# A change to a kernel

A Trainium2 kernel in raw Bass. Each change is traced through the code before it is run; then its result is given, and at the end why.

## The inputs

From the reference program:

~~~python
D_MODEL = 1024
BATCH = 1
SEQ = 512
DEPTH = 2
HEAD_DIM = 64
MOBA_HEADS = 8
SB_HEADS = 8
MOBA_WIDTH = MOBA_HEADS * HEAD_DIM
SB_WIDTH = SB_HEADS * HEAD_DIM
ATTN_IN = 3 * (MOBA_WIDTH + SB_WIDTH)
ATTN_OUT = MOBA_WIDTH + SB_WIDTH
MOBA_BLOCK = 256
MOBA_TOPK = 3
MOBA_Q_CHUNK = 32
SB_Q_BLOCK = 128
ROPE_THETA = 500000.0
ROPE_DIMS = HEAD_DIM // 4
GDN_HEADS = 8
GDN_HEAD_DIM = 128
GDN_WIDTH = GDN_HEADS * GDN_HEAD_DIM
GDN_IN = 4 * GDN_WIDTH + 2 * GDN_HEADS
GDN_CONV = 4
GDN_CHUNK = 64
FFN_HIDDEN = -(-8 * D_MODEL // (3 * 256)) * 256
N_EVEN = (DEPTH + 1) // 2
N_ODD = DEPTH // 2
EPS = 1e-6
GRID_W = 64
CTX_LEN = 256
N_GROUPS = 4
GROUP_W = D_MODEL // N_GROUPS
A_HEADS = GROUP_W // HEAD_DIM
A_KV_HEADS = A_HEADS // 2
A_WINDOW = 128
BLK = 128
CONV_CH = GROUP_W
CONV_K = 31
C_HEADS = GROUP_W // HEAD_DIM
C_QK_DIM = HEAD_DIM // 2
C_V_DIM = HEAD_DIM
D_HEADS = GROUP_W // HEAD_DIM
NA_KH = 8
NA_KW = 16
FFN_HIDDEN_2 = -(-8 * D_MODEL // (3 * 256)) * 256
def setup_inputs(seed=0):
    out = dict(first_inputs(seed))
    for name, value in second_inputs(seed + 1).items():
        if name != "x":
            out[name + "_2"] = value
    return out
def setup_inputs(seed=0):
    import zlib
    import numpy as np
    out = dict(_drawn_inputs(seed))
    spreads = {}
    factors = {'norm_mix_g': 2.925,
     'gdn_norm_g': 5.172,
     'attn_sink_2': 8.0,
     'conv_b_2': 8.0,
     'conv_ln_g_2': 3.568,
     'conv_ln_b_2': 21.39,
     'diff_lq1_2': 8.0,
     'diff_lk1_2': 8.0,
     'diff_lq2_2': 8.0,
     'diff_lk2_2': 8.0,
     'diff_subln_g_2': 4.237,
     'na_rpb_2': 44.154,
     'norm_ffn_g': 3.169}
    for name, (base, spread) in spreads.items():
        noise = np.random.default_rng([zlib.crc32(name.encode()), seed]).standard_normal(out[name].shape)
        drawn = base * np.exp(spread * noise) if base else spread * noise
        out[name] = jnp.asarray(drawn.astype(out[name].dtype))
    for name, factor in factors.items():
        out[name] = (out[name] * factor).astype(out[name].dtype)
    return out
~~~

## The kernel

This version passes the check below. Parts that the changes do not touch are left out, as marked.

~~~python
from contextlib import ExitStack
import numpy as np
import concourse.bass as bass
from concourse import mybir
F32 = mybir.dt.float32
F32R = mybir.dt.float32r
I32 = mybir.dt.int32
ALU = mybir.AluOpType
ACT = mybir.ActivationFunctionType
AX_X = mybir.AxisListType.X
P = 128
D = 1024
DC = D // P
T = 512
TC = 256
TA = T + TC
NT = T // P
# ... lines 18 to 22 left out
SLOTS = 4
TILE = DC * 256
UP = FC // 2
DOWN = UP * P
# ... lines 27 to 51 left out
def linear_plan():
    plan = []
    for layer in range(4):
# ... lines 55 to 60 left out
        for s, _, _ in passes(layer):
            for half in range(2):
                up, down = f"up{layer}{s}{half}", f"down{layer}{s}{half}"
# ... lines 64 to 72 left out
def build_program(nc, w_tiles, d_tiles, xT, ctxT, positions, consts, params, rope_tables, outT):
    COUNT = {step[0]: step[2] for step in linear_plan()}
    G0, E0, at, read = {}, {}, 0, 8
    FROM = {}
    seen = {"w": 0, "d": 0}
    for name, kind, n, filled, _, again in linear_plan():
        G0[name], FROM[name] = at, FROM[again] if again else seen[kind]
        E0[name] = read
# ... lines 81 to 83 left out
    ctx = ExitStack()
    with ctx:
        def sb(name, shape, dt=F32):
            return ctx.enter_context(nc.sbuf_tensor(name, shape, dt))
        def sem(name):
            return ctx.enter_context(nc.semaphore(name))
        ring = sb("ring", [P, SLOTS, TILE])
        X = sb("X", [P, DC, TA])
        CN = sb("CN", [P, CONST_W])
        PR = sb("PR", [P, PARAM_W])
        MOD = sb("MOD", [P, 2, 48, 2])
# ... lines 95 to 98 left out
        with ExitStack() as mixer:
            def part(name, shape, dt=F32):
                return mixer.enter_context(nc.sbuf_tensor(name, shape, dt))
            BIG = part("BIG", [P, 32 * T])
            WORK = part("WORK", [P, 9216])
            H = part("H", [P, DC, TA])
            part("END", [P, 1152])
# ... lines 106 to 111 stand in the diff
            NORMED = part("NORMED", [P, DC, T], F32)
            NORM_SQ = part("NORM_SQ", [P, 2, T], F32)
            NORM_RSTD = part("NORM_RSTD", [P, T], F32)
            part("HIDDEN_REST", [P, (2 * UP - 11) * T])
# ... lines 116 to 118 left out
            with ExitStack() as units:
                units.enter_context(nc.sbuf_tensor("UNIT_GAP", [P, 2 * TILE], F32R))
                U_HI = units.enter_context(nc.sbuf_tensor("U_HI", [P, 2, TILE // 2], F32R))
                U_LO = units.enter_context(nc.sbuf_tensor("U_LO", [P, 2, TILE // 2], F32R))
            W_HI, W_LO = part("W_HI", [P, 2, TILE]), part("W_LO", [P, 2, TILE])
            H_HI, H_LO = part("H_HI", [P, DC, T]), part("H_LO", [P, DC, T])
        PS = ctx.enter_context(nc.psum_tensor("PS", [P, 4096], F32))
# ... lines 126 to 136 left out
        tile_done = sem("tile_done")
        evac_done = sem("evac_done")
# ... lines 139 to 144 left out
        def sig(name):
            if name not in scratch:
                scratch[name] = sem(name)
            return scratch[name]
        class Chain:
            def __init__(self, eng, s):
                self.eng, self.s, self.n = eng, s, 0
            def __call__(self, ins):
                ins.then_inc(self.s, 1)
                self.n = self.n + 1
                self.eng.wait_ge(self.s, self.n)
        def over_tiles(eng, n, body, chain=None):
            rounds = n // SLOTS
            if rounds > 1:
                base, per = (chain.n, body.steps * SLOTS) if chain else (0, 0)
                with eng.Fori(0, rounds) as i:
                    if chain:
                        chain.n = i * per + base
                    for u in range(SLOTS):
                        body(i * SLOTS + u, u, i)
                if chain:
                    chain.n = base + per * rounds
            else:
                for i in range(rounds):
                    for u in range(SLOTS):
                        body(i * SLOTS + u, u, i)
            for u in range(n - rounds * SLOTS):
                body(rounds * SLOTS + u, u, rounds)
        def over_pairs(eng, n, first, second, chain=None, steps=0):
# ... lines 174 to 182 left out
        class Phase:
            def __init__(self):
                self.n = 0
            def end(self, eng):
                self.n += 1
                eng.drain().then_inc(phase_done, 1)
                eng.wait_ge(phase_done, 4 * self.n)
        BASE = {}
        def base(who, name, count):
            key = (who, name)
            at = BASE.get(key, 0)
            BASE[key] = at + count
            return at
        SEG1 = [(0, T)]
# ... lines 197 to 201 left out
        def pe_feature_tiles(pe, name, src, segs, n, first=0, chunks=2, nb=None):
            e0 = E0[name] + first
            nb = nb or 4 // len(segs)
            W = 4096 // nb
            def body(t, u, i):
                slot = wait_tile(pe, name, u + first, i)
                pe.wait_ge(evac_done, t + (e0 - nb + 1))
                buf = (u + first) % nb
                for j in range(chunks):
                    for s, (c0, w) in enumerate(segs):
                        o = buf * W + j * W // 2 + s * 512
                        for k in range(DC):
                            mm = pe.matmul(PS[:, o:o + w], ring[:, slot, k * 256 + j * P:k * 256 + (j + 1) * P],
                                           src[:, k, c0:c0 + w], start=k == 0, stop=k == DC - 1)
                mm.then_inc(tile_done, 1)
            over_tiles(pe, n, body)
        def act_copy_tiles(act, name, dst, segs, n, first=0, chunks=2, nb=None):
            g0 = G0[name] + first
            nb = nb or 4 // len(segs)
            W = 4096 // nb
            width = sum(w for _, w in segs)
            def body(t, u, i):
                act.wait_ge(tile_done, t + (g0 + 1))
                buf = (u + first) % nb
                act.activation(dst[:, bass.ds((t + first) * 2, chunks), 0:width],
                               PS[:, buf * W:buf * W + W].rearrange("p (j c) -> p j c", j=2)[:, 0:chunks, 0:width],
                               ACT.Copy).then_inc(evac_done, 1)
            over_tiles(act, n, body)
        def pe_token_tiles(pe, name, tokens, n, first, cols=256, nb=4):
            e0 = E0[name] + first
            W = 4096 // nb
            for t in range(n):
                slot = wait_tile(pe, name, first + t, 0)
                pe.wait_ge(evac_done, e0 + t - nb + 1)
                o = (first + t) % nb * W
                for a in range(tokens // P):
                    for k in range(DC):
                        mm = pe.matmul(PS[:, o + a * 256:o + a * 256 + cols], H[:, k, a * P:(a + 1) * P],
                                       ring[:, slot, k * 256:k * 256 + cols], start=k == 0, stop=k == DC - 1)
                mm.then_inc(tile_done, 1)
        def act_token_tiles(act, name, dst, tokens, n, first, cols=256, nb=4, col0=0):
            g0 = G0[name] + first
            W = 4096 // nb
            A = tokens // P
            for t in range(n):
                act.wait_ge(tile_done, g0 + t + 1)
                o = (first + t) % nb * W
# ... lines 249 to 274 stand in the diff
        NEXT = {}
        for _layer in range(4):
            for _s, _, _ in passes(_layer):
                _names = [f"{_kind}{_layer}{_s}{_half}" for _half in range(2) for _kind in ("up", "down")]
                NEXT.update(zip(_names, _names[1:]))
        def side(name):
            return COUNT[name] > OWN[name]
        def parts_of(name):
            return DOWN if name.startswith("down") else TILE
        def round_tile(act, name, u, i, m, used=None):
            g = G0[name] + u
            apart = 2 if side(name) else 1
            b = (SPLIT[name] + (u // apart if not isinstance(m, int) else m)) % 2
            act.wait_ge(tile_loaded[g % SLOTS], (i + g // SLOTS + 1) * 16)
            act.wait_ge(tile_done, used if used else i * SLOTS + (g - 2 * apart + 1))
            w = parts_of(name)
            act.activation(W_HI[:, b, 0:w], ring[:, g % SLOTS, 0:w], ACT.Copy).then_inc(sig("tile_rounded"), 1)
        def takes_rest(name):
            return "vector" if name[-2] == "1" else "gpsimd"
        def rest_tile(eng, name, u, i, m, used=None):
            g = G0[name] + u
            apart = 2 if side(name) else 1
            b = (SPLIT[name] + (u // apart if not isinstance(m, int) else m)) % 2
            eng.wait_ge(sig("tile_rounded"), m + (SPLIT[name] + 1))
            w = parts_of(name)
            eng.tensor_tensor(W_LO[:, b, 0:w], ring[:, g % SLOTS, 0:w], W_HI[:, b, 0:w].bitcast(F32),
                              ALU.subtract).then_inc(sig("tile_split"), 1)
        def over_own(eng, name, body, between=None, chain=None, steps=0):
            pairs = side(name)
            n = OWN[name]
            per = 2 if pairs else SLOTS
            apart = SLOTS // per
            rounds = (n - 1) // per
            base = chain.n if chain else 0
            def step(m, v, i):
# ... lines 310 to 320 stand in the diff
                step(m, m, 0)
        def next_own(eng, name, split, m, u, i):
            if split is rest_tile and takes_rest(name) == "gpsimd" and eng is not nc.gpsimd:
                return
            n = OWN[name]
            if not isinstance(m, int) or m < n - 1:
                split(eng, name, u + (2 if side(name) else 1), i, m + 1)
            elif name in NEXT:
                split(eng, NEXT[name], 0, 0, 0, G0[name] + (2 if side(name) else 1) * (n - 2) + 1)
        def pe_three(pe, o, w, hi, lo, x_hi, x_lo, n, wait=None):
            for k in range(n):
                if wait:
                    wait(k)
                pe.matmul(PS[:, o:o + w], hi(k), x_hi(k), start=k == 0, stop=False)
                pe.matmul(PS[:, o:o + w], hi(k), x_lo(k), start=False, stop=False)
                mm = pe.matmul(PS[:, o:o + w], lo(k), x_hi(k), start=False, stop=k == n - 1)
            return mm
# ... lines 338 to 343 stand in the diff
            def product(m, u, i):
                v = u // (2 if side(name) else 1)
                b = (SPLIT[name] + v) % 2
                pe.wait_ge(sig("tile_split"), m + (SPLIT[name] + 1))
                pe.wait_ge(evac_done, m + (e0 - 1))
                for j in range(2):
                    col = lambda k: slice(k * 256 + j * P, k * 256 + (j + 1) * P)
                    mm = pe_three(pe, (v % 2) * 1024 + j * 512, w, lambda k: W_HI[:, b, col(k)], lambda k: W_LO[:, b, col(k)],
                                  lambda k: H_HI[:, k, 0:w], lambda k: H_LO[:, k, 0:w], DC, normed if j == 0 else None)
                mm.then_inc(tile_done, 1)
            if side(name):
                half = int(name[-1])
                with pe.Fori(0, UP // 2) as i:
                    for v in range(2):
                        product(i * 2 + v, 2 * v, i)
                        pe_ada_tile(pe, layer + 1, i * 2 + (half * (UP + 1) + v), v)
                product(UP - 1, 2 * (UP - 1), 0)
                pe_ada_tile(pe, layer + 1, half * (UP + 1) + UP - 1, 0)
            else:
                over_own(pe, name, product)
        def act_up(act, name, w):
            g0, e0 = G0[name], E0[name]
            apart = 2 if side(name) else 1
            def body(m, u, i):
                v = u // apart % 2
                next_own(act, name, round_tile, m, u, i)
                act.wait_ge(tile_done, i * SLOTS + (g0 + u + 1))
                act.wait_ge(evac_done, m + (e0 - 1))
                act.activation(GATED[:, v, 0:w], PS[:, v * 1024:v * 1024 + w], ACT.Silu).then_inc(sig("gate_silu"), 1)
                act.wait_ge(evac_done, m + (e0 + 1))
                act.activation(HID_HI[:, bass.ds(m, 1), 0:w], HIDDEN[:, v:v + 1, 0:w], ACT.Copy).then_inc(sig("hidden_rounded"), 1)
            over_own(act, name, body)
        def dve_up(dve, layer, name, w, chain):
# ... lines 377 to 379 left out
            def body(m, u, i):
                v = u // apart % 2
                next_own(dve, name, rest_tile, m, u, i)
                dve.wait_ge(sig("gate_silu"), m + (b + 1))
                dve.tensor_tensor(HIDDEN[:, v, 0:w], GATED[:, v, 0:w], PS[:, v * 1024 + 512:v * 1024 + 512 + w],
                                  ALU.mult).then_inc(evac_done, 1)
                dve.wait_ge(sig("hidden_rounded"), m + (b2 + 1))
                dve.tensor_tensor(HID_LO[:, bass.ds(m, 1), 0:w], HIDDEN[:, v:v + 1, 0:w],
                                  HID_HI[:, bass.ds(m, 1), 0:w].bitcast(F32), ALU.subtract).then_inc(sig("hidden_split"), 1)
            over_own(dve, name, body,
                     lambda m, u, i: dve_ada_tile(dve, layer + 1, name, u, i, (u // 2) % 2, chain), chain,
                     ada_steps(layer + 1) if side(name) else 0)
        def pe_down(pe, layer, name, w):
            e0 = E0[name]
# ... lines 394 to 397 left out
            def product(m, u, i):
                b, o = (SPLIT[name] + u) % 2, 2048 + (u % 2) * 512
                pe.wait_ge(sig("tile_split"), m + (SPLIT[name] + 1))
                pe.wait_ge(evac_done, m + (e0 - 1))
                col = lambda k: slice(k * P, (k + 1) * P)
                pe_three(pe, o, w, lambda k: W_HI[:, b, col(k)], lambda k: W_LO[:, b, col(k)],
                         lambda k: HID_HI[:, k, 0:w], lambda k: HID_LO[:, k, 0:w], UP, wait_hidden).then_inc(tile_done, 1)
            over_own(pe, name, product)
            if "after_" + name in G0:
                pe_ada_tile(pe, layer + 1, int(name[-1]) * (UP + 1) + UP, 1)
# ... lines 408 to 414 stand in the diff
            after = "after_" + name
            def body(m, u, i):
                next_own(dve, name, rest_tile, m, u, i)
                if after in G0 and isinstance(m, int) and m == DC - 1:
                    dve_ada_tile(dve, layer + 1, after, 0, 0, 1, chain)
                dve.wait_ge(tile_done, i * SLOTS + (g0 + u + 1))
                o = 2048 + (u % 2) * 512
                dve.scalar_tensor_tensor(out=X[:, bass.ds(m, 1), c0:c0 + w], in0=PS[:, o:o + w].rearrange("p (a c) -> p a c", a=1),
                                         scalar=gate[:, bass.ds(m, 1)], in1=X[:, bass.ds(m, 1), c0:c0 + w],
                                         op0=ALU.mult, op1=ALU.add).then_inc(evac_done, 1)
            over_own(dve, name, body)
            if after in G0 and name[-1] == "1":
                dve_ada_end(dve, layer + 1, after, chain)
        def act_split_norm(act, name, c0, w, chain, shift):
            if name in SPLIT:
                round_tile(act, name, 0, 0, 0, G0[name])
            b_mm = base("act", "split_norm_summed", DC)
            b_n = base("act", "split_norm_scaled", DC)
            for k in range(DC):
                if k >= 2:
                    act.wait_ge(sig("split_norm_summed"), b_mm + k - 1)
                act.activation(NORM_SQ[:, k % 2, 0:w], X[:, k, c0:c0 + w], ACT.Square).then_inc(sig("split_norm_squared"), 1)
# ... lines 437 to 448 left out
        def dve_split_norm(dve, name, c0, w, gain, shift):
# ... lines 450 to 459 left out
            for k in range(DC):
                dve.wait_ge(sig("split_norm_rounded"), b_r + k + 1)
                dve.scalar_tensor_tensor(out=H_LO[:, k, 0:w], in0=NORMED[:, k, 0:w], scalar=shift[:, k:k + 1],
                                         in1=H_HI[:, k, 0:w].bitcast(F32), op0=ALU.add,
                                         op1=ALU.subtract).then_inc(sig("chunk_normed"), 1)
# ... lines 465 to 469 left out
        def dve_ada_tile(dve, layer, name, u, i, buf, chain, apart=4):
            g = G0[name] + u
            dve.wait_ge(tile_loaded[g % SLOTS], (i + g // SLOTS + 1) * 16)
            if g >= apart or not isinstance(i, int):
                dve.wait_ge(tile_done, i * SLOTS + (g - apart + 1))
# ... lines 475 to 488 left out
        def pe_ada_tile(pe, layer, n, buf):
# ... lines 490 to 494 left out
            mm.then_inc(tile_done, 1)
        def pe_ada0(pe):
            over_tiles(pe, ADA // 2, lambda t, u, i: pe_ada_tile(pe, 0, t, u % 2))
        def dve_ada0(dve, chain):
# ... lines 499 to 502 left out
            base, per = chain.n, SLOTS * ada_steps(0)
# ... lines 504 to 509 left out
        def pe_attn_in(pe):
            e0 = E0["attn_in"]
            normed = wait_normed(pe)
            def start(m, v):
                pe.wait_ge(sig("tile_split"), m + (SPLIT["attn_in"] + 1))
                pe.wait_ge(evac_done, m + (e0 - 1))
                return W_HI[:, (SPLIT["attn_in"] + v) % 2, :], W_LO[:, (SPLIT["attn_in"] + v) % 2, :]
            def features(m, v, i):
                hi, lo = start(m, v)
                for j in range(2):
                    col = lambda k: slice(k * 256 + j * P, k * 256 + (j + 1) * P)
                    mm = pe_three(pe, v * 1024 + j * 512, T, lambda k: hi[:, col(k)], lambda k: lo[:, col(k)],
                                  lambda k: H_HI[:, k, :], lambda k: H_LO[:, k, :], DC, normed if j == 0 else None)
                mm.then_inc(tile_done, 1)
            over_pairs(pe, 8, features, lambda m, v, i: pe_ada_tile(pe, 0, m + ADA // 2, v))
            for m in range(8, 12):
                hi, lo = start(m, m % 2)
                for a in range(NT):
                    tok, col = slice(a * P, (a + 1) * P), lambda k: slice(k * 256, (k + 1) * 256)
                    mm = pe_three(pe, (m % 2) * 1024 + a * 256, 256, lambda k: H_HI[:, k, tok], lambda k: H_LO[:, k, tok],
                                  lambda k: hi[:, col(k)], lambda k: lo[:, col(k)], DC)
                mm.then_inc(tile_done, 1)
                pe_ada_tile(pe, 0, m + ADA // 2, m % 2)
        def act_attn_in(act):
            g0 = G0["attn_in"]
            def features(m, v, i):
                next_own(act, "attn_in", round_tile, m, 2 * v, i)
                act.wait_ge(tile_done, i * 4 + (g0 + 2 * v + 1))
                act.activation(QK1[:, bass.ds(m * 2, 2), :],
                               PS[:, v * 1024:(v + 1) * 1024].rearrange("p (j c) -> p j c", j=2),
                               ACT.Copy).then_inc(evac_done, 1)
            over_pairs(act, 8, features, lambda m, v, i: None)
            for m in range(8, 12):
                next_own(act, "attn_in", round_tile, m, 2 * m, 0)
                act.wait_ge(tile_done, g0 + 2 * m + 1)
                act.activation(V1[:, :, (m - 8) * 256:(m - 7) * 256],
                               PS[:, (m % 2) * 1024:(m % 2 + 1) * 1024].rearrange("p (a c) -> p a c", a=NT),
                               ACT.Copy).then_inc(evac_done, 1)
        def dve_attn_in(dve, chain):
            over_pairs(dve, 12, lambda m, v, i: dve_ada_tile(dve, 0, "attn_in", 2 * v + 1, i, v, chain),
                       lambda m, v, i: None, chain, ada_steps(0))
            dve_ada_end(dve, 0, "attn_in", chain)
        def dve_ada_end(dve, layer, name, chain, tiles=ADA):
            mod = MOD[:, layer % 2, :, :]
            n = 2 * tiles
            dve.wait_ge(tile_done, G0[name] + COUNT[name])
# ... lines 556 to 565 left out
        def act_norm(act, segs, chain, shift=None):
            width = sum(w for _, w in segs)
            b_mm = base("act", "norm_summed", DC)
            for k in range(DC):
                if k >= 2:
                    act.wait_ge(sig("norm_summed"), b_mm + k - 1)
                act.activation(SQ[k % 2][:, 0:width], X[:, k, 0:width], ACT.Square).then_inc(sig("norm_squared"), 1)
            act.wait_ge(sig("norm_summed"), b_mm + DC)
            chain(act.activation(RSTD[:, 0:width], PS[:, 0:width], ACT.Ln, scale=1.0 / D, bias=SM[:, 0:1]))
            act.activation(RSTD[:, 0:width], RSTD[:, 0:width], ACT.Exp, scale=-0.5).then_inc(sig("norm_rstd"), 1)
# ... lines 576 to 606 left out
        def pe_attention(pe, jobs):
# ... lines 608 to 642 left out
            per = len(jobs[0]["q"])
# ... lines 644 to 652 left out
        def dve_attention(dve, jobs, chain):
# ... lines 654 to 659 left out
            def score_part(s):
                n, m = maps[s]
                job = jobs[n]
                per = len(job["q"])
# ... lines 664 to 666 left out
                if s >= bufs:
                    dve.wait_ge(sig("turned"), b_t + (s - bufs) // per + 1)
# ... lines 669 to 688 left out
            def weight_part(s):
# ... lines 690 to 698 left out
                if m == 1:
                    chain(dve.tensor_scalar(inv, inv, job["neg_lam"], None, ALU.mult))
                    dve.scalar_tensor_tensor(out=S[:, 0:nk], in0=S[:, 0:nk], scalar=inv,
                                             in1=S_BUF[(s - 1) % bufs][:, 0:nk], op0=ALU.mult,
                                             op1=ALU.add).then_inc(sig("weights_ready"), 1)
# ... lines 704 to 714 left out
        def act_attention(act, jobs, chain):
# ... lines 716 to 731 left out
            def copy_turned(n):
# ... lines 733 to 736 left out
                act.activation(PT[n % 2][:, 0:nk], PS[:, 2048:2048 + nk], ACT.Copy).then_inc(sig("turned_copied"), 1)
            def copy_heads(n):
# ... lines 739 to 742 left out
                act.activation(job["out"], PS[off:off + 64, o:o + P], ACT.Copy).then_inc(sig("heads_copied"), 1)
            per = len(jobs[0]["q"])
# ... lines 745 to 759 left out
        def dve_rope(dve, chunks, chain):
            b = base("dve", "swapped", len(chunks))
            for n, (c, _, cos, sin) in enumerate(chunks):
# ... lines 763 to 766 left out
                dve.tensor_tensor(c, c, tmp, ALU.add).then_inc(sig("rotated"), 1)
# ... lines 768 to 844 left out
        def act_stick(act, chain):
# ... lines 846 to 859 left out
            def copy(h):
                off = (h % 2) * 64
                act.wait_ge(sig("stick_heads_ready"), h + 1)
                act.activation(H[off:off + 64, 4 + h // 2, 0:T], PS[off:off + 64, 3072 + (h % 2) * 512:3072 + (h % 2) * 512 + T],
                               ACT.Copy).then_inc(sig("stick_heads_copied"), 1)
# ... lines 865 to 872 left out
        def dve_stick(dve):
            for h in range(8):
                dve.wait_ge(sig("log_ready"), h + 1)
                a = (h % 2) * 1536
                dve.scalar_tensor_tensor(out=SP_[h % 2], in0=PS[:, a:a + SBW], scalar=0.0, in1=SP_[h % 2],
                                         op0=ALU.max, op1=ALU.add).then_inc(sig("softplus_ready"), 1)
# ... lines 879 to 913 left out
        def round_halves(act, t, u, i):
            g = G0["gdn_in"] + u
            for j in range(2):
                if j == 0:
                    act.wait_ge(tile_loaded[g % SLOTS], (i + g // SLOTS + 1) * 16)
                if not isinstance(t, int) or t > 0:
                    if j == 0:
                        act.wait_ge(sig("half_done"), t)
                    else:
                        act.wait_ge(tile_done, t + G0["gdn_in"])
                act.activation(U_HI[:, j, :].rearrange("p (k c) -> p k c", k=DC), half_tile(g % SLOTS, j),
                               ACT.Copy).then_inc(sig("half_rounded"), 1)
        def rest_halves(pool, t, u):
            for j in range(2):
                pool.wait_ge(sig("half_rounded"), t * 2 + (j + 1))
                pool.tensor_tensor(U_LO[:, j, :].rearrange("p (k c) -> p k c", k=DC), half_tile((G0["gdn_in"] + u) % SLOTS, j),
                                   U_HI[:, j, :].rearrange("p (k c) -> p k c", k=DC).bitcast(F32),
                                   ALU.subtract).then_inc(sig("half_split"), 1)
# ... lines 932 to 935 left out
        def act_gdn_in(act, chain):
            g0 = G0["gdn_in"]
# ... lines 938 to 943 left out
            def body(t, u, i):
                round_halves(act, t + 1, u + 1, i)
                act.wait_ge(tile_done, t + (g0 + 1))
                act.wait_ge(sig("convolved"), t + (b + 7))
                act.activation(CONV_IN[u % 2][:, :, 3:3 + T], PS[:, (u % 4) * 1024:(u % 4 + 1) * 1024]
                               .rearrange("p (j c) -> p j c", j=2), ACT.Copy).then_inc(evac_done, 1)
                if not isinstance(t, int) or t > 0:
                    silu(t - 1, u - 1)
# ... lines 952 to 956 left out
            for t in range(12, 16):
# ... lines 958 to 960 left out
                act.wait_ge(tile_done, g0 + t + 1)
                act.activation(GQ[:, 2 * t:2 * t + 2, :], PS[:, (t - 12) * 1024:(t - 11) * 1024]
                               .rearrange("p (j c) -> p j c", j=2), ACT.Silu).then_inc(evac_done, 1)
            act.wait_ge(sig("gates_ready"), 1)
            act.activation(GATES, PS[:, 0:T], ACT.Copy).then_inc(sig("gates_copied"), 1)
            act.wait_ge(tile_done, g0 + 17)
            act.activation(AB, PS[:, 512:1024].rearrange("p (c n) -> p c n", c=NT)[:, :, 0:2 * GH], ACT.Copy).then_inc(evac_done, 1)
        def dve_gdn_in(dve, chain):
            e0 = E0["gdn_in"]
# ... lines 970 to 974 left out
            def body(t, u, i):
                dve.wait_ge(evac_done, t + (e0 + 1))
                src = CONV_IN[u % 2]
                y2 = CONV_OUT[u % 2].rearrange("p (j c) -> p j c", j=2)
                dve.wait_ge(sig("conv_silu"), t + (b - 1))
                for tap in range(4):
                    for j in range(2):
                        y = y2[:, j:j + 1, :]
                        x = src[:, j:j + 1, tap:tap + T]
                        s = w[:, tap, bass.ds(t * 2 + j, 1)]
                        if tap == 0:
                            ins = dve.tensor_scalar(y, x, s, None, ALU.mult)
                        else:
                            ins = dve.scalar_tensor_tensor(out=y, in0=x, scalar=s, in1=y, op0=ALU.mult, op1=ALU.add)
                    if tap < 3:
                        chain(ins)
                    else:
                        ins.then_inc(sig("convolved"), 1)
            body.steps = 3
            over_tiles(dve, 12, body, chain)
        def pe_gdn_in(pe):
            e0 = E0["gdn_in"]
            normed = wait_normed(pe)
            def body(t, u, i):
                pe.wait_ge(evac_done, t + (e0 - 3))
                for j in range(2):
                    pe.wait_ge(sig("half_split"), t * 2 + (j + 1))
                    col = lambda k: slice(k * P, (k + 1) * P)
                    mm = pe_three(pe, (u % 4) * 1024 + j * 512, T, lambda k: U_HI[:, j, col(k)], lambda k: U_LO[:, j, col(k)],
                                  lambda k: H_HI[:, k, :], lambda k: H_LO[:, k, :], DC, normed if j == 0 else None)
                    mm.then_inc(tile_done if j else sig("half_done"), 1)
            over_tiles(pe, 16, body)
            pe.wait_ge(evac_done, e0 + 13)
# ... lines 1008 to 1013 left out
            mm.then_inc(tile_done, 1)
# ... lines 1015 to 1062 left out
        def dve_gdn_prep(dve, chain):
# ... lines 1064 to 1082 left out
            dve.scalar_tensor_tensor(out=GTMP, in0=GCUM, scalar=-1.0, in1=PS[:, 2048 + 32:2048 + 64], op0=ALU.mult,
                                     op1=ALU.add).then_inc(sig("gcum_ready"), 1)
# ... lines 1085 to 1145 left out
        def dve_gdn_inverse(dve, grp, chain):
            for n in range(0, 4, 2):
# ... lines 1148 to 1179 left out
                for lv in range(1, LEVELS):
                    for q in range(2):
# ... lines 1182 to 1186 left out
                        dve.tensor_tensor(XT[n + q], XT[n + q], gps(q, 1), ALU.subtract).then_inc(sig("inverse_step" + str(q)), 1)
        def act_gdn_inverse(act, grp, chain):
            for n in range(0, 4, 2):
# ... lines 1190 to 1194 left out
                for lv in range(1, LEVELS):
                    for q in range(2):
                        N = grp * 4 + n + q
                        act.wait_ge(sig("mx_ready" + str(q)), (N // 2) * (LEVELS - 1) + lv)
                        act.activation(gbuf(q, 4), gps(q, 0), ACT.Copy).then_inc(sig("mx_copied" + str(q)), 1)
# ... lines 1200 to 1286 left out
        def act_scan(act, grp):
            for c in range(NT):
# ... lines 1289 to 1299 left out
                act.activation(VNEW, bank4(2), ACT.Copy).then_inc(sig("vnew_copied"), 1)
# ... lines 1301 to 1343 left out
        LAST = 3
# ... lines 1345 to 1352 left out
        def act_in(act, layer):
            for first, n, chunks, segs in in_tiles(layer):
                if first == 0:
                    act_copy_tiles(act, f"in{layer}", Q2, segs, 2, 0, chunks, nb=2)
                    act.wait_ge(evac_done, E0[f"in{layer}"] + 2)
# ... lines 1358 to 1364 left out
        def dve_in(dve, layer, chain):
            l = layer - 2
            segs = SEG1 if layer == LAST else SEG2
# ... lines 1368 to 1421 left out
        def dve_conv_norm(dve, layer, chain):
# ... lines 1423 to 1450 left out
            dve.tensor_reduce(SM[:, 40:42], LTMP, AX_X, ALU.add).then_inc(sig("lam_sums"), 1)
# ... lines 1452 to 1484 left out
        def mixer_jobs(layer):
# ... lines 1486 to 1489 left out
            for h in range(4):
# ... lines 1491 to 1494 left out
                for i in qtiles:
                    q = Q2[r, QA + h % 2, i * P:(i + 1) * P]
                    if i < NT:
                        lo, hi = max(i - 1, 0), min(i + 1, NT - 1)
# ... lines 1499 to 1539 left out
        def act_sub_norm(act, layer, chain):
            w = T if layer == LAST else TA
            b = base("act", "heads_summed", 2)
            for n in range(2):
                act.activation(WORK[:, n * TA:n * TA + w], H[:, 4 + n, 0:w], ACT.Square).then_inc(sig("heads_squared"), 1)
            for n in range(2):
                act.wait_ge(sig("heads_summed"), b + n + 1)
                R = WORK[:, (2 + n) * TA:(2 + n) * TA + w]
                chain(act.activation(R, PS[:, n * 1024:n * 1024 + w], ACT.Ln, scale=1.0 / 64, bias=SM[:, 0:1]))
                act.activation(R, R, ACT.Exp, scale=-0.5).then_inc(sig("heads_rstd"), 1)
        def pe_sub_norm(pe, layer):
            b = base("pe", "heads_squared", 2)
            for n in range(2):
                pe.wait_ge(sig("heads_squared"), b + n + 1)
                for c0, w in SEG1 if layer == LAST else SEG2:
                    mm = pe.matmul(PS[:, n * 1024 + c0:n * 1024 + c0 + w], const("half64"), WORK[:, n * TA + c0:n * TA + c0 + w],
                                   start=True, stop=True)
                mm.then_inc(sig("heads_summed"), 1)
        def dve_sub_norm(dve, layer, chain):
            l = layer - 2
            w = T if layer == LAST else TA
            b = base("dve", "heads_rstd", 2)
            chain(dve.tensor_scalar(SM[:, 43:44], par("subg")[:, l:l + 1], 1.0 - lambda_init(l), None, ALU.mult))
            for n in range(2):
# ... lines 1564 to 1569 stand in the diff
            sp.dma_start(PR[:, :], params).then_inc(params_loaded, 16)
            def read_off(name, u, i):
                if name in SPLIT and not (side(name) and u % 2):
                    apart = 2 if side(name) else 1
                    return sig("tile_split"), i * (SLOTS // apart) + (SPLIT[name] + u // apart + 1)
                return tile_done, i * SLOTS + (G0[name] + u + 1)
            order = [(name, t) for name, _, n, _, _, _ in linear_plan() for t in range(n)]
            for name, kind, n, _, step, _ in linear_plan():
                src, width = (w_tiles, TILE) if kind == "w" else (d_tiles, DOWN)
                def load(u, i, last):
                    if last:
                        sp.wait_ge(*read_off(*last))
                    slot = (G0[name] + u) % SLOTS
                    sp.dma_start(ring[:, slot:slot + 1, 0:width],
                                 src[bass.ds((i * SLOTS + u) * step + FROM[name], 1), :, :]
                                 .rearrange("a p c -> p a c")).then_inc(tile_loaded[slot], 16)
                def load_one(t):
                    g = G0[name] + t
# ... lines 1588 to 1590 left out
                if name == "ada0":
                    sp.dma_start(CN[:, :], consts).then_inc(consts_loaded, 16)
                    sp.dma_start(X[:, :, 0:T], xT).then_inc(x_loaded, 16)
                    sp.dma_start(X[:, :, T:TA], ctxT).then_inc(x_loaded, 16)
                    sp.dma_start(POS.bitcast(I32), positions.to_broadcast([P, T])).then_inc(tables_loaded, 16)
                rounds = n // SLOTS
# ... lines 1597 to 1602 left out
            for k in range(DC):
                sp.wait_ge(sig("out_normed"), k + 1)
                sp.dma_start(outT[:, k, :], H[:, k, 0:T]).then_inc(stored, 16)
            sp.wait_ge(stored, 16 * DC)
        @block.tensor
        def _(pe):
            ph = Phase()
            pe.wait_ge(consts_loaded, 16)
            for layer in range(4):
                segs = SEG1 if layer < 2 or layer == LAST else SEG2
# ... lines 1613 to 1620 left out
                if layer == 0:
                    pe_attn_in(pe)
                    ph.end(pe)
                    pe_rope(pe, rope1_chunks())
                    ph.end(pe)
                    pe_attention(pe, causal_jobs())
# ... lines 1627 to 1633 stand in the diff
                    pe_gdn_prep(pe)
                    ph.end(pe)
                    for grp in range(2):
                        pe_gdn_inverse(pe, grp)
                        ph.end(pe)
                        pe_scan(pe, grp)
# ... lines 1640 to 1646 stand in the diff
                    pe_conv_norm(pe, layer)
                    ph.end(pe)
                    pe_bias(pe, layer - 2)
                    ph.end(pe)
                    singles, doubles = mixer_jobs(layer)
                    pe_attention(pe, singles)
                    ph.end(pe)
                    pe_attention(pe, doubles)
# ... lines 1655 to 1661 stand in the diff
                    for half in range(2):
                        pe_up(pe, layer, f"up{layer}{s}{half}", w)
                        pe_down(pe, layer, f"down{layer}{s}{half}", w)
                    ph.end(pe)
                if layer in (1, 3):
                    pe_norm(pe, SEG1)
                    ph.end(pe)
        @block.scalar
        def _(act):
# ... lines 1671 to 1674 left out
            act.drain().then_inc(evac_done, 8)
            for layer in range(4):
                segs = SEG1 if layer < 2 or layer == LAST else SEG2
# ... lines 1678 to 1680 left out
                mod = MOD[:, layer % 2, :, :]
                if layer < 2:
                    if layer == 1:
                        round_halves(act, 0, 0, 0)
                    act_split_norm(act, ("attn_in", "gdn_in")[layer], 0, T, chain, mod[:, 0:DC, 0])
# ... lines 1686 to 1688 left out
                if layer == 0:
# ... lines 1690 to 1695 left out
                    act.activation(SIN1, SIN1, ACT.Copy, scale=const("sign")).then_inc(sig("angles_done"), 1)
# ... lines 1697 to 1713 left out
                else:
# ... lines 1715 to 1721 left out
                    singles, doubles = mixer_jobs(layer)
                    act_attention(act, singles, chain)
                    ph.end(act)
                    act_attention(act, doubles, chain)
# ... lines 1726 to 1737 stand in the diff
                    ph.end(act)
        @block.vector
        def _(dve):
            ph = Phase()
# ... lines 1742 to 1746 left out
            for layer in range(4):
                segs = SEG1 if layer < 2 or layer == LAST else SEG2
# ... lines 1749 to 1751 left out
                mod = MOD[:, layer % 2, :, :]
                if layer < 2:
                    dve_split_norm(dve, ("attn_in", "gdn_in")[layer], 0, T, GAIN[:, layer, 0, :, 0], mod[:, 0:DC, 0])
                else:
                    dve_norm(dve, SEG2, GAIN[:, layer % 2, 0, :, :], H, "norm_scaled")
                    ph.end(dve)
                if layer == 0:
# ... lines 1759 to 1761 left out
                    dve.wait_ge(sig("angles_done"), 1)
                    dve_rope(dve, rope1_chunks(), chain)
                    ph.end(dve)
                    dve_attention(dve, causal_jobs(), chain)
# ... lines 1766 to 1772 stand in the diff
                    dve_gdn_prep(dve, chain)
                    ph.end(dve)
                    for grp in range(2):
                        dve_gdn_inverse(dve, grp, chain)
                        ph.end(dve)
                        dve_scan(dve, grp)
# ... lines 1779 to 1785 stand in the diff
                    dve_conv_norm(dve, layer, chain)
                    ph.end(dve)
                    dve_bias(dve, layer - 2)
                    ph.end(dve)
                    singles, doubles = mixer_jobs(layer)
                    dve_attention(dve, singles, chain)
                    ph.end(dve)
                    dve_attention(dve, doubles, chain)
# ... lines 1794 to 1800 stand in the diff
                    for half in range(2):
                        dve_up(dve, layer, f"up{layer}{s}{half}", w, chain)
                        dve_down(dve, layer, f"down{layer}{s}{half}", mod[:, 5 * DC:6 * DC, s], c0, w, chain)
                    ph.end(dve)
                if layer in (1, 3):
                    dve_norm(dve, SEG1, FIN_G[layer // 2], *((X, "block_normed") if layer == 1 else (H, "out_normed")))
                    ph.end(dve)
        @block.gpsimd
        def _(pool):
            ph = Phase()
            for layer in range(4):
                if layer == 0:
                    ph.end(pool)
                    rest_tile(pool, "attn_in", 0, 0, 0)
                    pool_rest(pool, "attn_in")
# ... lines 1816 to 1832 left out
                        pool_gdn_inverse(pool, grp)
                        ph.end(pool)
                        ph.end(pool)
                    ph.end(pool)
# ... lines 1837 to 1842 stand in the diff
                        rest_tile(pool, f"up{layer}{s}0", 0, 0, 0)
                    for half in range(2):
                        pool_rest(pool, f"up{layer}{s}{half}")
                        pool_rest(pool, f"down{layer}{s}{half}")
# ... lines 1847 to 1849 left out
def constants():
# ... lines 1851 to 1860 left out
    def swap(width, half):
        m = np.zeros((P, P))
        for x in range(P):
            y = x % width
            if y < 2 * half:
# ... lines 1866 to 1891 left out
def axial_tables():
    out = np.zeros((P, 4, T), np.float32)
    t = np.arange(T)
    row, col = (t // 64).astype(np.float32), (t % 64).astype(np.float32)
# ... lines 1896 to 1908 left out
def padded(w, width=256):
# ... lines 1910 to 1919 left out
def weight_tiles(i):
    w, d = [], []
    ada = [column_tiles(i["ada_w"][0]), column_tiles(i["ada_w"][1]), column_tiles(i["w_ada_2"][0]), column_tiles(i["w_ada_2"][1])]
    for layer in range(4):
# ... lines 1924 to 1937 left out
        else:
# ... lines 1939 to 1944 left out
            up = up_tiles(i["w_gate_2"][l], i["w_up_2"][l])
# ... lines 1946 to 1994 left out
~~~

## The check

Each version is built for the chip and then run in the instruction-level simulator with its race detector on. The run must end, and the outputs must be finite and agree with the reference within bounds. A version can fail by a data race, a semaphore race, a deadlock, NaN or inf, wrong values, a read of memory that it has not written, or a refusal by the build. The simulator fills memory that was never written with NaN and refuses most reads of bytes that still belong to an earlier tile.

## Change 1, to the kernel above

~~~diff
--- before.py
+++ after.py
@@ -106,6 +106,9 @@
         with ExitStack() as ffn:
             def part(name, shape, dt=F32R):
                 return ffn.enter_context(nc.sbuf_tensor(name, shape, dt))
+            with ExitStack() as heads:
+                O_HI = heads.enter_context(nc.sbuf_tensor("O_HI", [P, DC, TA], F32R))
+                O_LO = heads.enter_context(nc.sbuf_tensor("O_LO", [P, DC, TA], F32R))
             with ExitStack() as hidden:
                 HID_HI = hidden.enter_context(nc.sbuf_tensor("HID_HI", [P, UP, T], F32R))
                 HID_LO = hidden.enter_context(nc.sbuf_tensor("HID_LO", [P, UP, T], F32R))
@@ -249,26 +252,9 @@
                 act.activation(dst[:, :, col0 + t * 256:col0 + t * 256 + cols],
                                PS[:, o:o + A * 256].rearrange("p (a c) -> p a c", a=A)[:, :, 0:cols],
                                ACT.Copy).then_inc(evac_done, 1)
-        def dve_residual_tiles(dve, name, gate, segs, n):
-            g0 = G0[name]
-            nb = 4 // len(segs)
-            W = 4096 // nb
-            def body(t, u, i):
-                dve.wait_ge(tile_done, t + (g0 + 1))
-                buf = u % nb
-                for j in range(2):
-                    for s, (c0, w) in enumerate(segs):
-                        o = buf * W + j * W // 2 + s * 512
-                        m = t * 2 + j
-                        ins = dve.scalar_tensor_tensor(
-                            out=X[:, bass.ds(m, 1), c0:c0 + w], in0=PS[:, o:o + w].rearrange("p (a c) -> p a c", a=1),
-                            scalar=gate[:, bass.ds(m, 1), s], in1=X[:, bass.ds(m, 1), c0:c0 + w],
-                            op0=ALU.mult, op1=ALU.add)
-                ins.then_inc(evac_done, 1)
-            over_tiles(dve, n, body)
         SPLIT, _n = {}, 0
         for _step in linear_plan():
-            if _step[0].startswith(("attn_in", "up", "down")):
+            if _step[0].startswith(("attn", "gdn_out", "out", "up", "down")):
                 SPLIT[_step[0]] = _n
                 _n += _step[3]
         OWN = {_step[0]: _step[3] for _step in linear_plan()}
@@ -310,11 +296,12 @@
                 if pairs and between:
                     between(m, v * apart + 1, i)
                 body(m, v * apart, i)
-            with eng.Fori(0, rounds) as i:
-                if chain:
-                    chain.n = i * (per * steps) + base
-                for v in range(per):
-                    step(i * per + v, v, i)
+            if rounds:
+                with eng.Fori(0, rounds) as i:
+                    if chain:
+                        chain.n = i * (per * steps) + base
+                    for v in range(per):
+                        step(i * per + v, v, i)
             if chain:
                 chain.n = base + per * steps * rounds
             for m in range(rounds * per, n):
@@ -338,6 +325,44 @@
         def wait_normed(pe):
             b = base("pe", "chunk_normed", DC)
             return lambda k: pe.wait_ge(sig("chunk_normed"), b + k + 1)
+        def pe_out(pe, name, segs):
+            e0 = E0[name]
+            b = base("pe", "heads_split", DC)
+            for m in range(OWN[name]):
+                hi, lo = W_HI[:, (SPLIT[name] + m) % 2, :], W_LO[:, (SPLIT[name] + m) % 2, :]
+                pe.wait_ge(sig("tile_split"), SPLIT[name] + m + 1)
+                pe.wait_ge(evac_done, e0 + m - 1)
+                for j in range(2):
+                    for c0, w in segs:
+                        col = lambda k: slice(k * 256 + j * P, k * 256 + (j + 1) * P)
+                        mm = pe_three(pe, out_column(m, j, c0), w, lambda k: hi[:, col(k)], lambda k: lo[:, col(k)],
+                                      lambda k: O_HI[:, k, c0:c0 + w], lambda k: O_LO[:, k, c0:c0 + w], DC,
+                                      (lambda k: pe.wait_ge(sig("heads_split"), b + k + 1)) if m == j == c0 == 0 else None)
+                mm.then_inc(tile_done, 1)
+        def out_column(m, j, c0):
+            return (m % 2) * 2048 + j * 1024 + c0
+        def act_out(act, name, segs):
+            width = sum(w for _, w in segs)
+            round_tile(act, name, 0, 0, 0, G0[name])
+            for k in range(DC):
+                act.activation(O_HI[:, k, 0:width], H[:, k, 0:width], ACT.Copy).then_inc(sig("heads_rounded"), 1)
+            act_round(act, name)
+        def dve_out(dve, name, gate, segs):
+            width = sum(w for _, w in segs)
+            b = base("dve", "heads_rounded", DC)
+            rest_tile(dve, name, 0, 0, 0)
+            for k in range(DC):
+                dve.wait_ge(sig("heads_rounded"), b + k + 1)
+                dve.tensor_tensor(O_LO[:, k, 0:width], H[:, k, 0:width], O_HI[:, k, 0:width].bitcast(F32),
+                                  ALU.subtract).then_inc(sig("heads_split"), 1)
+            for m in range(OWN[name]):
+                dve.wait_ge(tile_done, G0[name] + m + 1)
+                for j in range(2):
+                    for s, (c0, w) in enumerate(segs):
+                        o, x = out_column(m, j, c0), X[:, 2 * m + j, c0:c0 + w]
+                        ins = dve.scalar_tensor_tensor(out=x, in0=PS[:, o:o + w], scalar=gate[:, 2 * m + j, s:s + 1], in1=x,
+                                                       op0=ALU.mult, op1=ALU.add)
+                ins.then_inc(evac_done, 1)
         def pe_up(pe, layer, name, w):
             e0 = E0[name]
             normed = wait_normed(pe) if name[-1] == "0" else None
@@ -408,7 +433,7 @@
         def pool_rest(pool, name):
             if takes_rest(name) == "gpsimd":
                 over_own(pool, name, lambda m, u, i: next_own(pool, name, rest_tile, m, u, i))
-        def act_down(act, name):
+        def act_round(act, name):
             over_own(act, name, lambda m, u, i: next_own(act, name, round_tile, m, u, i))
         def dve_down(dve, layer, name, gate, c0, w, chain):
             g0 = G0[name]
@@ -1564,6 +1589,7 @@
                 dve.wait_ge(sig("heads_rstd"), b + n + 1)
                 dve.scalar_tensor_tensor(out=H[:, 4 + n, 0:w], in0=H[:, 4 + n, 0:w], scalar=SM[:, 43:44],
                                          in1=WORK[:, (2 + n) * TA:(2 + n) * TA + w], op0=ALU.mult, op1=ALU.mult)
+        OUTPUT = ("attn_out", "gdn_out", "out2", "out3")
         block = ctx.enter_context(nc.Block())
         @block.sync
         def _(sp):
@@ -1627,7 +1653,7 @@
                     ph.end(pe)
                     pe_stick(pe)
                     ph.end(pe)
-                    pe_feature_tiles(pe, "attn_out", H, SEG1, 4)
+                    pe_out(pe, "attn_out", SEG1)
                 elif layer == 1:
                     pe_gdn_in(pe)
                     ph.end(pe)
@@ -1640,7 +1666,7 @@
                         ph.end(pe)
                     pe_gdn_out(pe)
                     ph.end(pe)
-                    pe_feature_tiles(pe, "gdn_out", H, SEG1, 4)
+                    pe_out(pe, "gdn_out", SEG1)
                 else:
                     pe_in(pe, layer)
                     ph.end(pe)
@@ -1655,7 +1681,7 @@
                     ph.end(pe)
                     pe_sub_norm(pe, layer)
                     ph.end(pe)
-                    pe_feature_tiles(pe, f"out{layer}", H, segs, 4)
+                    pe_out(pe, f"out{layer}", segs)
                 ph.end(pe)
                 for s, c0, w in passes(layer):
                     pe_split_norm(pe, w)
@@ -1726,12 +1752,13 @@
                     ph.end(act)
                     act_sub_norm(act, layer, chain)
                     ph.end(act)
+                act_out(act, OUTPUT[layer], segs)
                 ph.end(act)
                 for s, c0, w in passes(layer):
                     act_split_norm(act, f"up{layer}{s}0", c0, w, chain, mod[:, 3 * DC:4 * DC, s])
                     for half in range(2):
                         act_up(act, f"up{layer}{s}{half}", w)
-                        act_down(act, f"down{layer}{s}{half}")
+                        act_round(act, f"down{layer}{s}{half}")
                     ph.end(act)
                 if layer in (1, 3):
                     act_norm(act, SEG1, chain)
@@ -1766,7 +1793,7 @@
                     ph.end(dve)
                     dve_stick(dve)
                     ph.end(dve)
-                    dve_residual_tiles(dve, "attn_out", mod[:, 2 * DC:3 * DC, :], SEG1, 4)
+                    dve_out(dve, "attn_out", mod[:, 2 * DC:3 * DC, :], SEG1)
                 elif layer == 1:
                     dve_gdn_in(dve, chain)
                     ph.end(dve)
@@ -1779,7 +1806,7 @@
                         ph.end(dve)
                     dve_gdn_out(dve)
                     ph.end(dve)
-                    dve_residual_tiles(dve, "gdn_out", mod[:, 2 * DC:3 * DC, :], SEG1, 4)
+                    dve_out(dve, "gdn_out", mod[:, 2 * DC:3 * DC, :], SEG1)
                 else:
                     dve_in(dve, layer, chain)
                     ph.end(dve)
@@ -1794,7 +1821,7 @@
                     ph.end(dve)
                     dve_sub_norm(dve, layer, chain)
                     ph.end(dve)
-                    dve_residual_tiles(dve, f"out{layer}", mod[:, 2 * DC:3 * DC, :], segs, 4)
+                    dve_out(dve, f"out{layer}", mod[:, 2 * DC:3 * DC, :], segs)
                 ph.end(dve)
                 for s, c0, w in passes(layer):
                     dve_split_norm(dve, f"up{layer}{s}0", c0, w, GAIN[:, layer % 2, 1, :, s], mod[:, 3 * DC:4 * DC, s])
@@ -1837,6 +1864,7 @@
                 else:
                     for _ in range(5):
                         ph.end(pool)
+                pool_rest(pool, OUTPUT[layer])
                 ph.end(pool)
                 for s, _, _ in passes(layer):
                     if takes_rest(f"up{layer}{s}0") == "gpsimd":
~~~

### Trace

1. Inventory, in the diff's order.
- Hunk 1 adds `O_HI` and `O_LO`, each [P, DC, TA] in F32R, inside the ffn stack, then frees them.
- Hunk 2 drops `dve_residual_tiles` and widens `SPLIT` to attn_out, gdn_out, out2 and out3. That moves `tile_rounded` and `tile_split` values, and also `read_off`.
- Hunk 3 guards the `Fori` in `over_own` with `if rounds`.
- Hunk 4 adds `pe_out`, `out_column`, `act_out` and `dve_out`, with semaphores `heads_rounded` and `heads_split`, PSUM halves of 2048 columns, and buffers W_HI, W_LO and X.
- Hunk 5 renames `act_down` to `act_round`. Hunk 6 adds `OUTPUT`.
- The PE, ACT and DVE hunks call the new functions in the output phase. The Pool hunk adds `pool_rest(pool, OUTPUT[layer])`.

2. Do `O_HI` and `O_LO` overlap anything live? The mixer stack closes before the ffn stack opens, so the two share addresses. O_HI takes 8*768*4 = 24 KiB at 0 to 24 KiB of that region, and O_LO takes 24 to 48. BIG is 0 to 64 KiB, WORK 64 to 100, H 100 to 124. Both new tensors therefore lie in BIG, clear of H. HID_HI and HID_LO reserve 2*11*512*4 = 44 KiB. GATED and HIDDEN come from lines left out, probably 8 KiB, which would put W_HI and W_LO beyond 48. Without the lines left out W_HI would start at 44. The exact gap is not printed. H_LO may cover H, but it is written only in the later split norm, after `ph.end`.

3. Does `over_own` with four tiles run properly? If the left-out plan gives OWN = 4 with no side tiles, as the old calls with n = 4 suggest, then per = 4 and rounds = 3 // 4 = 0. The new guard skips an empty Fori, and the tail runs m = 0, 1, 2, 3 with u = m, i = 0. `next_own` splits tiles 1, 2 and 3. At m = 3 the name is not in `NEXT`, so nothing more is split. Each of tiles 1 to 3 is rounded exactly once on ACT, and tile 0 by `act_out`.

4. PSUM: m = 0 gives 0 and 1024, m = 1 gives 2048 and 3072, m = 2 returns to 0. With SEG2 the widest j block spans 768 of 1024 columns, and a segment starting at 512 has its own 512-column bank. PE for m waits `evac_done >= e0 + m - 1`; at m = 2 that is e0 + 1, the DVE's completion of m = 0. The DVE waits `tile_done >= G0 + m + 1`, attached to the last matmul. Matmuls complete in order, so both j groups are done. Reuse is ordered.

5. Operands: `scalar_tensor_tensor` takes one tensor from PSUM and one from SBUF, plus a [P, 1] gate. X rows 2m+j run 0 to 7. `rest_tile` on Pool touches only SBUF. The O_LO subtract has both inputs in SBUF starting at partition 0. These are legal.

6. O_HI and O_LO: DVE waits `heads_rounded >= b + k + 1`. PE waits `heads_split >= b + k + 1` in the first product only, and later products follow it on the PE queue. H itself was finished before the preceding phase end. All chunks are written before use.

7. Who splits which weight tile? `takes_rest` looks at `name[-2]`: "u" for attn_out and gdn_out, "t" for out2 and out3. None is "1", so Pool takes the rest. Pool calls only `pool_rest`, whose m = 0, 1, 2 split tiles 1, 2, 3. Tile 0 comes from `rest_tile(dve, name, 0, 0, 0)` in `dve_out`. Coverage is complete, but DVE and Pool both increment `tile_split` in one phase.

8. Can the two increments swap? Put S = SPLIT[name], g = G0[name].
- ACT rounds tile 0 (`tile_rounded` = S+1), copies eight chunks of H with no wait on the DVE, then rounds tile 1.
- For tile 1 ACT waits `tile_done >= (g+1) - 2 + 1 = g`, already true before the phase. It then raises `tile_rounded` to S+2.
- DVE waits `tile_rounded >= S+1` and splits tile 0. Pool waits `tile_rounded >= S+2` and splits tile 1.
Nothing makes Pool wait for the DVE. In program terms Pool's increment may take `tile_split` from S to S+1 while the DVE's tile 0 is unfinished. The eight copies give only time, not an order.

9. Who waits for S+1? PE, at m = 0: `pe.wait_ge(sig("tile_split"), SPLIT[name] + m + 1)`. Its first matmul additionally waits for `heads_split >= b + 1`, incremented by a DVE instruction behind tile 0's subtract on a strict FIFO queue. That may shield W_LO's data, but the semaphore wait itself remains satisfiable by either increment.

10. SP has no such shield. `read_off` now returns `tile_split, SPLIT + u + 1` for output tile 0. The load that reuses that ring slot, g + 4, waits only for S+1. If Pool's tile 1 supplied it, the DMA would overwrite the ring slot while the DVE subtracts tile 0 from it. So the ambiguous wait also guards a real hazard.

11. Does the ambiguity spread to later tiles? S+2 needs both increments, because tile 2 is rounded only after `tile_done >= g + 1`, when PE has finished tile 0, which needed all of `heads_split`. From S+2 on, the values are unambiguous. Elsewhere the printed up and down code assigns a whole pass to one engine through `takes_rest`, with `ph.end` between passes. attn_in splits tile 0 on Pool too. The mixed pair is new here.

12. Deadlock: tile 0 on ACT waits `tile_done >= g`, met by earlier phases. Pool, DVE and PE then each have their source, and all four engines still reach the phase end. No cycle appears.

13. Weighing: the arithmetic, the banks and the coverage hold. The fault is the first `tile_split` threshold of each output projection, first met in layer 0 at attn_out. Two unordered increments, DVE's and Pool's, can meet it in every schedule analysis. The usual timing probably puts the DVE first, so the values would come out right and the ring overwrite would remain latent. A semaphore race should be reported ahead of the possible data race on the ring slot.

Verdict before the run: it fails with a semaphore race (chance of passing: 13 in 100).

### Result

The version failed with a semaphore race.

~~~text
SemaphoreRace: Pool (I-24524) increments semaphore 114:tile_split from 13 to 14 and is not ordered after SP (I-184)'s wait for it >= 13, which can be met by DVE (I-18815) (incremented it to 13) and also by this update: on hardware the wait may pass after either.
~~~

## Trying a fix

Step 10 found it: SPLIT of attn_out is 12, so SP's wait for 13 can be met by DVE (12 to 13) or by Pool, whose printed update is 13 to 14. Tile 0's split must be ordered before Pool's tile 1; moving it to Pool gives queue order.

~~~diff
--- before.py
+++ after.py
@@ -351,5 +351,4 @@
             width = sum(w for _, w in segs)
             b = base("dve", "heads_rounded", DC)
-            rest_tile(dve, name, 0, 0, 0)
             for k in range(DC):
                 dve.wait_ge(sig("heads_rounded"), b + k + 1)
@@ -1865,4 +1864,5 @@
                     for _ in range(5):
                         ph.end(pool)
+                rest_tile(pool, OUTPUT[layer], 0, 0, 0)
                 pool_rest(pool, OUTPUT[layer])
                 ph.end(pool)
~~~

All four splits of each output projection now come from Pool in tile order, as for attn_in, so each tile_split value has one source and the ring slot is read before SP reloads it. The count stays four per projection, and tile 0 still waits for tile_rounded. PE's heads_split source is unchanged. The remaining risk is a second fault hidden behind the first, in the left-out address layout or a later layer's phases. Chance of passing: 87 in 100.

The patched version passed the check.

The run confirms that Pool's queue order for tiles 0 to 3 settles the race in all four output projections, and that the address layout raised no second fault; the patched version was not run on a chip. The patch cures the fault. It gives up the DVE's share of the weight splits, so tile 0's subtract no longer runs on a separate engine from tile 1's. A wait on Pool for the DVE's increment before tile 1's split would order the pair too; it was not tried.

## Why change 1 failed

The rule comes from the message and from how counted waits work: an increment that a wait did not count is safe when it is ordered after the wait, or after the increments that the wait counted. The update on Pool's tile 1 was ordered after neither.

Before the change the output tiles were not in `SPLIT`. `read_off` therefore returned `tile_done`, which PE raises in queue order, and no second engine could meet SP's wait.

A chip could be harmed: engines are unsynchronized by the Trainium skill's page "Trainium Architecture — The Big Picture", and if Pool incremented first, SP's DMA could overwrite the slot while the DVE still subtracts from it. That needs a late DVE; not run. PE's data was shielded by `heads_split`, which stood behind the DVE's subtract.

The trace in hindsight. Step 8 decided it, with step 10 naming SP's wait, the one in the message. Step 2 rested on left-out lines for the start of W_HI, and step 3 on OWN = 4; the patched version keeps both the overlay and the tile loop, so in the simulator they raise no fault. The ring overwrite of step 10 is absent from the patched version, where Pool splits tile 0 before tile 1.

To carry over. When a change shares a counted semaphore's increments between engines, check for each threshold whether the other engine's increment can reach it first, and include the DMA queue's waits for buffer reuse, not just the consumer's.
